# A change to a kernel

A Trainium2 kernel in Tile. Each change is traced through the code before it is run; then its result is given, and at the end why.

## The inputs

From the reference program:

~~~python
D_MODEL = 1024
BATCH = 1
SEQ = 1024
DEPTH = 1
PLE_DIM = 256
NORM_EPS = 1e-6
SSD_HEADS = 8
SSD_HEAD_DIM = 64
SSD_WIDTH = SSD_HEADS * SSD_HEAD_DIM
SSD_GROUPS = 2
SSD_STATE = 128
SSD_CONV = 4
SSD_CHUNK = 128
SSD_CONV_CH = SSD_WIDTH + 2 * SSD_GROUPS * SSD_STATE
DIFF_HEADS = 4
DIFF_QK_DIM = 32
DIFF_V_DIM = 2 * DIFF_QK_DIM
DIFF_QK_WIDTH = DIFF_HEADS * 2 * DIFF_QK_DIM
DIFF_WIDTH = DIFF_HEADS * DIFF_V_DIM
Q_BLOCK = 128
REL_BUCKETS = 32
REL_MAX_DIST = 128
MLSTM_HEADS = 4
MLSTM_HEAD_DIM = 64
MLSTM_WIDTH = MLSTM_HEADS * MLSTM_HEAD_DIM
MLSTM_CHUNK = 128
MIX_WIDTH = SSD_WIDTH + DIFF_WIDTH + MLSTM_WIDTH
FFN_HIDDEN = 256 * (-(-(8 * D_MODEL) // (3 * 256)))
IN_SPLITS = (SSD_WIDTH, SSD_CONV_CH, SSD_HEADS,
             DIFF_QK_WIDTH, DIFF_QK_WIDTH, DIFF_WIDTH,
             MLSTM_WIDTH, MLSTM_WIDTH, MLSTM_WIDTH, MLSTM_WIDTH, MLSTM_HEADS, MLSTM_HEADS)
IN_COLS = sum(IN_SPLITS)
kernel_name = "hybrid_ssd_diffattn_mlstm_trunk"
~~~

The reference program's inputs, by name, type and shape:

~~~text
x: float32 [1, 1024, 1024]
p: float32 [1, 1, 1024, 256]
norm1_w: float32 [1, 1024]
w_in: float32 [1, 1024, 3344]
ssd_conv_w: float32 [1, 4, 1024]
ssd_conv_b: float32 [1, 1024]
ssd_dt_bias: float32 [1, 8]
ssd_a_log: float32 [1, 8]
ssd_d: float32 [1, 8]
ssd_norm_w: float32 [1, 512]
diff_lq1: float32 [1, 32]
diff_lk1: float32 [1, 32]
diff_lq2: float32 [1, 32]
diff_lk2: float32 [1, 32]
diff_norm_w: float32 [1, 64]
rel_bias: float32 [32, 4]
mlstm_i_bias: float32 [1, 4]
mlstm_f_bias: float32 [1, 4]
mlstm_norm_w: float32 [1, 256]
w_out: float32 [1, 1024, 1024]
norm2_w: float32 [1, 1024]
w_ffn_gate: float32 [1, 1024, 2816]
w_ffn_up: float32 [1, 1024, 2816]
w_ffn_down: float32 [1, 2816, 1024]
ple_gate_w: float32 [1, 1024, 1024]
ple_proj_w: float32 [1, 256, 1024]
final_norm_w: float32 [1024]
~~~

## The kernel

This version passes the check below. Parts that the changes do not touch are left out, as marked.

~~~python
import math
from contextlib import ExitStack, contextmanager
import numpy as np
import concourse.bass as bass
import concourse.tile as tile
from concourse import mybir
from concourse.masks import make_identity
from concourse._compat import with_exitstack
F32 = mybir.dt.float32
F32R = mybir.dt.float32r
AF = mybir.ActivationFunctionType
ALU = mybir.AluOpType
AX = mybir.AxisListType
PSUM = bass.MemoryType.PSUM
DRAM = bass.MemoryType.DRAM
P = 128
S = 1024
D = 1024
NT = S // P
KT = D // P
H2 = 512
EPS = 1e-6
FF = 2816
NF = FF // P
C_Z, C_XBC, C_DT, C_DQ, C_DK, C_DV = 0, 512, 1536, 1544, 1800, 2056
C_MQ, C_MK, C_MV, C_MO, C_MI = 2312, 2568, 2824, 3080, 3336
SMALL = 99
def layout(i):
# ... lines 29 to 37 left out
    tiles = [w[:, c:c + P] for c in c0]
# ... lines 39 to 46 left out
    def col(v, n):
        return np.asarray(v).reshape(n, P).T
    def row(v):
        return np.broadcast_to(np.asarray(v).reshape(1, -1), (P, np.asarray(v).size))
    cwt = np.asarray(i["ssd_conv_w"])[0].reshape(4, 8, P).transpose(2, 1, 0).reshape(P, 32)
    dsk = np.asarray(i["ssd_d"])[0].reshape(4, 2).T
    o["small"] = np.concatenate([
        cwt, col(i["ssd_conv_b"], 8), col(i["ssd_norm_w"], 4), col(i["mlstm_norm_w"], 2),
        np.tile(np.asarray(i["diff_norm_w"])[0], 2)[:, None], np.repeat(dsk, 64, axis=0),
# ... lines 56 to 67 left out
class InOrder:
    def __init__(self, tc, pe):
        self.tc, self.pe, self.last = tc, pe, None
    def _behind(self, ins):
        if self.last is not None:
            self.tc.add_manual_dep(ins.ins, self.last.name, mybir.DependencyInfo(
                mybir.DependencyClass.NoSync, mybir.DependencyReason.DATA), reason="program order")
        self.last = ins.ins
        return ins
    def matmul(self, *args, **kw):
        return self._behind(self.pe.matmul(*args, **kw))
    def transpose(self, *args, **kw):
        return self._behind(self.pe.transpose(*args, **kw))
    def dma_start(self, *args, **kw):
        return self._behind(self.pe.dma_start(*args, **kw))
@with_exitstack
def trunk(ctx: ExitStack, tc: tile.TileContext, a, out):
# ... lines 85 to 87 left out
    const = ctx.enter_context(tc.tile_pool(name="const", bufs=1))
    raw = ctx.enter_context(tc.tile_pool(name="raw", bufs=1))
    stream = ctx.enter_context(tc.tile_pool(name="stream", bufs=2))
    gp = ctx.enter_context(tc.tile_pool(name="gp", bufs=4))
    ymp = ctx.enter_context(tc.tile_pool(name="ymp", bufs=2))
    dram = ctx.enter_context(tc.tile_pool(name="dram", bufs=1, space=DRAM))
    def right(name, bufs=1):
        return tc.alloc_tile_pool(name=name, bufs=bufs, side="right", reuse_waits="tile")
    def left(name, bufs=1):
        return tc.alloc_tile_pool(name=name, bufs=bufs, side="left", reuse_waits="tile")
    def psum(name, bufs):
        return tc.alloc_tile_pool(name=name, bufs=bufs, space=PSUM, reuse_waits="tile")
    ident = const.tile([P, P], F32, name="ident")
    make_identity(nc, ident)
    ones = const.tile([P, P], F32, name="ones")
    pool.memset(ones, 1.0)
    tri = const.tile([P, P], F32, name="tri")
    pool.affine_select(tri, ones, pattern=[[1, P]], compare_op=ALU.is_ge, fill=0.0, base=0, channel_multiplier=-1)
    mhalf = const.tile([P, 16], F32, name="mhalf")
    pool.memset(mhalf, -0.5)
    def split(src, hi, lo, eng):
        act.copy(hi, src)
        eng.tensor_tensor(lo, src, hi.bitcast(F32), ALU.subtract)
    def load_split(src, hi, lo, eng, pl=None, bufs=1):
        r_ = (pl or raw).tile([P] + list(hi.shape)[1:], F32, tag="raw", name="raw", bufs=bufs)
        sync.dma_start(r_, src)
        split(r_, hi, lo, eng)
    def mm3_steps(ps, pairs):
        n = len(pairs)
        for i, (lh, ll, rh, rl) in enumerate(pairs):
            pe.matmul(ps, lh, rh, start=(i == 0), stop=False)
            pe.matmul(ps, lh, rl, start=False, stop=False)
            pe.matmul(ps, ll, rh, start=False, stop=(i == n - 1))
            yield
    def mm3(ps, pairs):
        for _ in mm3_steps(ps, pairs):
            pass
    up = left("up", 4)
    def parts(half, name):
        return [[up.tile([P, 4, H2], F32R, tag="AB"[half], name=f"{name}{half}{i}{j}") for j in range(2)]
                for i in range(2)]
    uT = [parts(half, "uT") for half in range(2)]
    def uh(half, k):
        return uT[half][0][k // 4][:, k % 4, :]
    def ul(half, k):
        return uT[half][1][k // 4][:, k % 4, :]
# ... lines 134 to 136 left out
    dv = p1pre.tile([P, NT, 256], F32, name="dv")
    p0 = right("p0", 1)
    arena = ymp.tile([P, 4 * H2], F32, tag="ym", name="arena")
    used = [0]
    def carve(parts_, *shape):
        n = math.prod(shape)
        v = arena[0:parts_, used[0]:used[0] + n]
        used[0] += n
        return v if len(shape) == 1 else v.rearrange(
            "p (a b) -> p a b", b=shape[1]) if len(shape) == 2 else v.rearrange(
            "p (a b c) -> p a b c", b=shape[1], c=shape[2])
    gt = carve(P, NT, 16)
    ps0 = psum("ps0", 2)
    GW = 272
    wdvh = p0.tile([P, KT, GW], F32R, name="wdvh")
    wdvl = p0.tile([P, KT, GW], F32R, name="wdvl")
    sm = const.tile([P, SMALL], F32, name="sm")
    lq = p0.tile([P, P], F32, name="lq")
    buckets = p0.tile([32, 388], F32, name="buckets")
# ... lines 156 to 168 left out
    def rstd(ps, n, width, pl, eps=None):
        ms = pl.tile([P, width], F32, tag=f"ms{width}", name="ms", bufs=1)
        if eps is None:
            dve.tensor_scalar(ms, ps, 1.0 / n, EPS, ALU.mult, ALU.add)
        else:
            dve.scalar_tensor_tensor(ms, ps, 1.0 / n, eps, ALU.mult, ALU.add)
        rs = pl.tile([P, width], F32, tag=f"rs{width}", name="rs", bufs=1)
        pool.tensor_tensor(rs, ms, mhalf[:, :width], ALU.pow)
        return rs
    def token_rstd(sq, ps, n, pl):
        nt = sq.shape[-1] // P
        for t in range(nt):
            pe.matmul(ps[:, t:t + 1], sq[:, t * P:(t + 1) * P], ones[:, 0:1], start=True, stop=True)
        return rstd(ps[:, 0:nt], n, nt, pl)
    def spread(rs, pb):
        for t in range(rs.shape[-1]):
            pe.transpose(pb[:, t * P:(t + 1) * P], rs[:, t:t + 1].to_broadcast([P, P]), ident)
    @contextmanager
    def late(n):
        tc.cur_priority += n
        yield
        tc.cur_priority -= n
    def w_tile():
        return stream.tile([P, 2, KT, P], F32R, tag="st8", name="w")
    def split_w(src, w):
        for k in range(0, KT, 2):
            split(src[:, k:k + 2], w[:, 0, k:k + 2], w[:, 1, k:k + 2], pool)
    def load_w(src):
        w = w_tile()
        r_ = raw.tile([P, KT, P], F32, tag="raw", name="raw")
        sync.dma_start(r_, src)
        split_w(r_, w)
        return w
    KS = ((5, 6), (4, 5))
    XQ = 4
    xt = [[gp.tile([P, 4, H2], F32, tag="g8", name="xt") for _ in range(2)] for _ in range(2)]
    def x_tokens(t0, n):
        half, c = t0 // H2, slice(t0 % H2, t0 % H2 + n)
        return [xt[half][k // 4][:, k % 4, c] for k in range(KT)]
    def load_x(t0, n):
        half, m = t0 // H2, H2 // n
        for k in range(0, KT, m):
            sync.dma_start(xt[half][k // 4][:, k % 4:k % 4 + m, t0 % H2:t0 % H2 + n],
                           x[k * P:(k + m) * P, t0:t0 + n].rearrange("(i p) s -> p i s", p=P))
    def x_squares(t0, n):
        v = x_tokens(t0, n)
        ssq = p0.tile([P, n], F32, tag="ssq", name="ssq", bufs=2)
        act.activation(ssq, v[0], AF.Square)
        for k in range(1, KT):
            sq = p0.tile([P, n], F32, tag="sq", name="sq", bufs=4)
            act.activation(sq, v[k], AF.Square)
            dve.tensor_tensor(ssq, ssq, sq, ALU.add)
        return token_rstd(ssq, ps0.tile([P, 4], F32, tag="st", name="st", bufs=1), D, p0)
    def norm1(t0, n, rs):
        half, c = t0 // H2, slice(t0 % H2, t0 % H2 + n)
        pb = ps0.tile([P, n], F32, tag="rb", name="rb", bufs=1)
        spread(rs, pb)
        for k, v in enumerate(x_tokens(t0, n)):
            un = p0.tile([P, n], F32, tag="un", name="un", bufs=3)
            dve.scalar_tensor_tensor(un, v, n1w[:, k:k + 1], pb, ALU.mult, ALU.mult)
            split(un, uh(half, k)[:, c], ul(half, k)[:, c], dve)
    warm = p0.tile([P, 1], F32, name="warm")
    act.activation(warm, ones[:, 0:1], AF.Exp)
    load_x(0, 256)
    sync.dma_start(sm, a["small"][:, 0:SMALL])
    wqk = ymp.tile([P, 2, KT, P], F32, tag="ym", name="wqk")
    wdv = []
    for kk in range(0, KT, 2):
        if kk == XQ:
            load_x(256, 256)
        sync.dma_start(wqk[:, :, kk:kk + 2], a["w_tiles"][0:2, :, kk:kk + 2].rearrange("t p k c -> p t k c"))
        w_ = p0.tile([P, 2, GW], F32, tag="wdv", name="wdv", bufs=4)
        sync.dma_start(w_, a["w_dvg"][:, kk:kk + 2, :])
        wdv.append(w_)
    sync.dma_start(buckets, a["buckets"])
    sync.dma_start(lq, a["small"][:, SMALL:SMALL + P])
    load_x(H2, H2)
    skew = dram.tile([4, P * 384], F32, name="skew")
    rows = dram.tile([4, 384], F32, name="rows")
    def bias_rows():
        pb = pj.tile([4, 384], F32, tag="pj", name="pb")
        pe.matmul(pb, rb, oh, start=True, stop=True)
        bs = p0.tile([4, 384], F32, name="bs")
        act.copy(bs, pb)
        sync.dma_start(rows, bs)
        sync.dma_start(skew.rearrange("h (p u) -> p h u", u=384), rows[None].to_broadcast([P, 4, 384]))
    rs0 = x_squares(0, 256)
    wq, wk = w_tile(), w_tile()
    for k in range(0, KT, 2):
        if k == 2:
            norm1(0, 256, rs0)
        ks_ = slice(k, k + 2)
        split(wqk[:, 0, ks_], wq[:, 0, ks_], wq[:, 1, ks_], pool)
        split(wqk[:, 1, ks_], wk[:, 0, ks_], wk[:, 1, ks_], pool)
        split(wdv[k // 2], wdvh[:, ks_], wdvl[:, ks_], pool)
    q_d = [dram.tile([P, 4, S], F32, name=f"q_d{i}") for i in range(2)]
    k_d = [dram.tile([P, 4, S], F32, name=f"k_d{i}") for i in range(2)]
    def qk_evac(dst, parts_, scale):
        def evac(ps, half):
            c = slice(half * H2, (half + 1) * H2)
            t_ = gp.tile([P, 4, H2], F32, tag="g8", name="qk")
            act.activation(t_[:, 0, :], ps, AF.Copy, scale=scale)
            dve.tensor_copy(t_[:, 1, :].bitcast(F32R), t_[:, 0, :])
            dve.tensor_tensor(t_[:, 2, :], t_[:, 0, :], t_[:, 1, :], ALU.subtract)
            for r, part in enumerate(parts_):
                sync.dma_start(dst[r * 32:(r + 1) * 32, :, c].rearrange("d m s -> (d m) s"), t_[:, 1 + part, :])
        return evac
    def q_evac(hp):
        return qk_evac(q_d[hp], (0, 0, 1, 1), -(32.0 ** -0.5))
    def k_evac(hp):
        return qk_evac(k_d[hp], (0, 1, 0, 1), 1.0)
    def proj_pairs(w, half):
        return [(w[:, 0, k, :], w[:, 1, k, :], uh(half, k), ul(half, k)) for k in range(KT)]
    def dv_steps(half, t, name):
        c = slice(t * P, (t + 1) * P)
        ps = ps0.tile([P, GW], F32, tag="pd", name=name, bufs=4)
        return ps, mm3_steps(ps, [(uh(half, k)[:, c], ul(half, k)[:, c], wdvh[:, k, :], wdvl[:, k, :])
                                  for k in range(KT)])
    def dv_evac(half, t, ps):
        act.copy(dv[:, 4 * half + t, :], ps[:, 0:256])
        dve.tensor_copy(gt[:, 4 * half + t, :], ps[:, 256:272])
    pq, pk = (pj.tile([P, H2], F32, tag="pj", name=n) for n in ("pq", "pk"))
    pds = []
    for t0 in (0, 256):
        c = slice(t0, t0 + 256)
        steps = [mm3_steps(ps[:, c], [(w[:, 0, k, :], w[:, 1, k, :], uh(0, k)[:, c], ul(0, k)[:, c]) for k in range(KT)])
                 for ps, w in ((pq, wq), (pk, wk))]
# ... lines 296 to 311 left out
    pq, pk = (pj.tile([P, H2], F32, tag="pj", name=n) for n in ("pq", "pk"))
    for _ in zip(mm3_steps(pq, proj_pairs(wq, 1)), mm3_steps(pk, proj_pairs(wk, 1))):
# ... lines 314 to 317 left out
        ps, st = dv_steps(1, t, "pd")
        for _ in st:
# ... lines 320 to 326 left out
    SCB = 3
    psa = psum("psa", 2)
    def projections():
        n, w = 0, None
        while True:
# ... lines 332 to 334 left out
            else:
                w = w or load_w(a["w_tiles"][i])
                nxt = None
                for half in range(2):
                    ps = pj.tile([P, H2], F32, tag="pj", name="pj")
                    for k, _ in enumerate(mm3_steps(ps, proj_pairs(w, half))):
                        if half == 0 and k == 3:
                            nxt = next_w(n)
                        if k == 3 and rest[0]:
                            rest[0]()
                        yield 0.64
# ... lines 346 to 350 left out
    def next_w(n):
        for i, _ in jobs[n + 1:]:
            if i is not None:
                return load_w(a["w_tiles"][i])
        return None
# ... lines 356 to 358 left out
    def fill(us):
        owed[0] += us
        while owed[0] > 0 and done[0] < len(jobs):
            step()
    def step():
        if not running:
            running.append(projections())
        owed[0] -= next(running[0])
    def finish(n):
        while done[0] < n:
            step()
        owed[0] = 0.0
        if rest[0]:
            rest[0]()
            rest[0] = None
    G = (4.0, 2.5, 3.0, 3.0, 2.5)
    nacs = const.tile([P, NT, 8], F32, name="nacs")
    dtv = const.tile([P, NT, 8], F32, name="dtv")
    dst = const.tile([P, NT, 8], F32, name="dst")
    cdec = const.tile([P, NT, 8], F32, name="cdec")
    rg = const.tile([P, NT, 4], F32, name="rg")
    es = const.tile([P, NT, 4], F32, name="es")
    em = const.tile([P, NT, 4], F32, name="em")
    nlam = const.tile([P, 1], F32, name="nlam")
    acs_d = dram.tile([64, P], F32, name="acs_d")
    nmx_d = dram.tile([32, P], F32, name="nmx_d")
    wi_d = dram.tile([32, P], F32, name="wi_d")
# ... lines 386 to 408 left out
    pcs = psa.tile([P, 2, NT, 12], F32, tag="pt", bufs=6 - SCB, name="pcs")
# ... lines 410 to 422 left out
    ptr = psa.tile([P, 2, P], F32, tag="pt", bufs=6 - SCB, name="ptr")
# ... lines 424 to 426 left out
    dve.tensor_copy(acsr, ptr[0:64, 0, :])
    sync.dma_start(acs_d, acsr)
    rr = carve(32, P)
    dve.tensor_copy(rr, ptr[0:32, 1, :])
# ... lines 431 to 433 left out
    psm = psa.tile([P, 4, 64], F32, tag="pt", bufs=6 - SCB, name="psm")
# ... lines 435 to 448 left out
    dve.tensor_scalar(nmx, cmx, mpc, -1.0, ALU.max, ALU.mult)
    sync.dma_start(nmx_d, nmx)
    wir = carve(32, P)
    act.activation(wir, nmx, AF.Exp, bias=mpc)
    sync.dma_start(wi_d, wir)
    nml = carve(32, P)
    dve.tensor_copy(nml, nmx[:, 127:128].to_broadcast([32, P]))
# ... lines 456 to 470 left out
    LATE = 600
    AW = 5
    L1, L2, L3 = 200, 0, -100
    R, F = (34, 42), (2.5, 0.8, 8.0)
    SF, ME, MF = (1.9, 1.9), 0.6, (2.2, 2.2, 2.2)
    bcg, xg = [], []
    def conv_job(i, dst_, j, d):
        prev = [None]
        def evac(ps, half):
            st = p1.tile([P, 3 + H2], F32, tag="cst", name="cst", bufs=2)
            if half == 0:
                pool.memset(st[:, 0:3], 0.0)
            else:
                pool.tensor_copy(st[:, 0:3], prev[0][:, H2:H2 + 3])
            act.copy(st[:, 3:], ps)
            prev[0] = st
            if not dst_:
                dst_.extend(gp.tile([P, 4, H2], F32, tag="g8", name="conv") for _ in range(2))
            o = dst_[half][:, d, :]
            act.activation(o, ps, AF.Identity, scale=cw[:, j, 3:4], bias=cb[:, j:j + 1])
            with late(L1):
                for i in range(3):
                    dve.scalar_tensor_tensor(o, st[:, i:i + H2], cw[:, j, i:i + 1], o, ALU.mult, ALU.add)
        return i, evac
    ym = [ymp.tile([P, 4, H2], F32, tag="ym", name=f"ym{i}") for i in range(2)]
    last_exp = [None]
    asum = const.tile([P, 2, 16], F32, name="asum")
    def attention(hp):
        tb = p1.tile([P, 1280], F32, tag="tb", name="tb", bufs=2)
        pool.memset(tb[:, 256:1024], 0.0)
        for hl, o in ((0, 1024), (1, 0)):
            sync.dma_start(tb[:, o:o + 256], skew[2 * hp + hl, 127:127 + P * 383]
                           .rearrange("(p u) -> p u", u=383)[:, 0:256])
            pool.affine_select(tb[:, o + P:o + 256], tb[:, o + P:o + 256], pattern=[[-1, P]],
                               compare_op=ALU.is_ge, fill=1e30, base=0, channel_multiplier=1)
        ks = {}
        def load_keys(i):
            ks[i] = p1.tile([P, 4, H2], F32R, tag="ks", name="ks", bufs=2)
            pool.dma_start(ks[i], k_d[hp][:, :, i * H2:(i + 1) * H2])
        for qb in (range(NT - 1, -1, -1) if hp == 0 else range(NT)):
# ... lines 511 to 514 left out
            q_ = p1.tile([P, 4, P], F32R, tag="qs", name="qs", bufs=2)
            pool.dma_start(q_, q_d[hp][:, :, qb * P:(qb + 1) * P])
            def col(hl, b, qb=qb):
                return b if hl == 0 or qb == 0 else (b - (qb - 1)) % (qb + 1)
            def runs(hl):
                o = []
                for b in range(qb + 1):
                    if o and col(hl, b) == o[-1][2] + o[-1][1] and col(hl, b) % 4 and b % 4:
                        o[-1][1] += 1
                    else:
                        o.append([b, 1, col(hl, b)])
                return o
            yield pair(hp, qb, q_, dict(ks), tb, col, [runs(hl) for hl in range(2)])
    def pair(hp, qb, q_, ks, tb, col, runs):
# ... lines 529 to 533 left out
        pv = psa.tile([P, P], F32, tag="pt", bufs=6 - SCB, name="pv")
        for b1 in range(0, qb + 1, 4):
            groups = [range(b0, min(b0 + 2, qb + 1)) for b0 in range(b1, min(b1 + 4, qb + 1), 2)]
            ts = []
            for g in groups:
                tp = psa.tile([P, 2, 2, P], F32, tag="pt", bufs=6 - SCB, name="tp")
# ... lines 540 to 543 left out
                t_ = zp.tile([P, 2, 2, P], F32, tag="t2", name="aT", bufs=3)
                with late(L3):
                    act.copy(t_[:, 0:len(g)], tp[:, 0:len(g)])
                ts.append(t_)
            yield
            for g, t_ in zip(groups, ts):
                for b in g:
                    for hl in range(2):
                        h = 2 * hp + hl
                        pe.matmul(pv[hl * 64:(hl + 1) * 64, :], dv[:, b, h * 64:(h + 1) * 64], t_[:, b % 2, hl, :],
                                  start=(b == 0), stop=(b == qb))
        act.copy(ym[qb // 4][:, hp, (qb % 4) * P:(qb % 4 + 1) * P], pv)
    def scores(hp, qb, hl, q_, ks, tb, runs, e):
        kl = (qb + 1) * P
        nm = p1.tile([P, 4], F32, tag="nm", name="nm", bufs=6)
        rs0 = asum[:, qb // 4, 4 * (qb % 4) + 2 * hp + hl:4 * (qb % 4) + 2 * hp + hl + 1]
        rs = p1.tile([P, 1], F32, tag="rs", name="rs", bufs=6)
        t_ = tb[:, 1280 - kl:1280] if hl == 0 else tb[:, 0:kl] if qb else tb[:, P:2 * P]
        for m in range(2):
            hm = 2 * hl + m
            if qb >= 4:
                em_ = p1.tile([P, S], F32, tag=f"e{m}", name="e", bufs=4 - 3 * m)
            elif m == 0:
                em_ = p1.tile([P, S], F32, tag="e0", name="e", bufs=4)
# ... lines 568 to 570 left out
            for c0 in range(0, qb + 1, 4):
                ps = psa.tile([P, H2], F32, tag="sc", name="sc", bufs=SCB)
                for b, n, c in runs:
                    if c // 4 == c0 // 4:
                        pe.matmul(ps[:, (c - c0) * P:(c - c0 + n) * P], q_[:, hm, :],
                                  ks[b // 4][:, hm, (b % 4) * P:(b % 4 + n) * P], start=True, stop=True)
                cc = slice(c0 * P, min(kl, (c0 + 4) * P))
                acc = nm[:, m + c0 // 2:m + c0 // 2 + 1]
                dve.tensor_tensor_reduce(em_[:, cc], ps[:, 0:cc.stop - cc.start], t_[:, cc], 1.0, low,
                                         ALU.add, ALU.min, acc)
                low = acc
# ... lines 582 to 586 left out
        with late(L2):
            rr_ = p1.tile([P, 1], F32, tag="rr", name="rr", bufs=6)
# ... lines 589 to 592 left out
    def run_attention():
# ... lines 594 to 597 left out
        for u in range(-1, len(order)):
            new = next(pairs, None)
            us = rate[order[u][0]] * (order[u][1] + AW) if u >= 0 else F[0]
            for part in range(4):
                if part == 3 and now:
                    next(now)
                if new:
                    next(new)
                fill(us)
                if part == 3 and now:
                    next(now, None)
                for _ in part == 0 and old or ():
                    pass
            old, now = now, new
        for _ in old:
# ... lines 613 to 616 left out
    finish(len(jobs))
    with tc.issue_after(last_exp[0].ins):
        for i in range(2):
            act.activation(bcg[i], bcg[i], AF.Silu)
# ... lines 621 to 627 left out
    mq = [p2.tile([P, 2, H2], F32, name=f"mq{i}") for i in range(2)]
    mk = [p2.tile([P, 2, H2], F32, name=f"mk{i}") for i in range(2)]
    v1 = p2.tile([P, NT, 4, 65], F32, name="v1")
    pool.memset(v1[:, :, :, 64:65], 1.0)
    def mx(shape, name):
        return psx.tile([P] + shape, F32, tag="mx", name=name)
    p2a = right("p2a", 1)
    def copy_job(i, dst_, j, scale):
        def evac(ps, half):
            act.activation(dst_[half][:, j, :], ps, AF.Copy, scale=scale)
        return i, evac
    def v_job(i, j):
        def evac(ps, half):
            st = zp.tile([P, H2], F32, tag="t2", name="vst", bufs=3)
            act.copy(st, ps)
            def by_token():
                tp = mx([4, P], "vtp")
                for b in range(4):
                    pe.transpose(tp[:, b, :], st[:, b * P:(b + 1) * P], ident)
                dve.tensor_copy(v1[:, 4 * half:4 * half + 4, 2 * j:2 * j + 2, 0:64],
                                tp.rearrange("p b (h e) -> p b h e", h=2))
            return by_token
        return i, evac
    state = [None, None]
    cst = [p2.tile([P, 4, 65], F32, name=f"cst{i}") for i in range(2)]
    for i in range(2):
        pool.memset(cst[i], 0.0)
    def ssd_chunk(c, g):
        half, cc = c // 4, slice((c % 4) * P, (c % 4 + 1) * P)
        hs = slice(4 * g, 4 * g + 4)
        xT = xg[half][:, 2 * g:2 * g + 2, cc]
        bT = bcg[half][:, g, cc]
        cT = bcg[half][:, 2 + g, cc]
        ar = p2a.tile([P, 4, P], F32, tag="ar", name="ar", bufs=3)
        sync.dma_start(ar, acs_d[c * 8 + 4 * g:c * 8 + 4 * g + 4, :].rearrange("(o h) l -> o h l", o=1)
                       .to_broadcast([P, 4, P]))
        dm = p2a.tile([P, 4, P], F32, tag="dm", name="dm", bufs=3)
# ... lines 665 to 669 left out
        cbm = p2a.tile([P, P], F32, tag="cbm", name="cbm", bufs=2)
# ... lines 671 to 675 left out
        xdt = p2a.tile([P, 4, 64], F32, tag="xdt", name="xdt", bufs=3)
# ... lines 677 to 680 left out
        if c < NT - 1:
            pb_ = mx([P], "pb_")
            pe.transpose(pb_, bT, ident)
            bn = p2a.tile([P, P], F32, tag="bn", name="bn", bufs=2)
            act.copy(bn, pb_)
            xds = p2a.tile([P, 4, 64], F32, tag="xds", name="xds", bufs=2)
            dve.tensor_tensor(xds, xdt, dst[:, c, hs, None].to_broadcast([P, 4, 64]), ALU.mult)
        yield
        py = mx([2, P], "py")
# ... lines 690 to 697 left out
        if c < NT - 1:
            pst = mx([4, 64], "pst")
            pe.matmul(pst, bn, xds, start=True, stop=True)
            new = p2a.tile([P, 4, 64], F32, tag="prev", name="prev", bufs=4)
# ... lines 702 to 712 left out
    def pipeline(units, lag, fills):
        units = list(units)
        n = len(units)
        for u in range(n + lag * (len(fills) - 1)):
            for i, us in enumerate(fills):
                if 0 <= u - lag * i < n:
                    next(units[u - lag * i])
                    fill(us)
    def mlstm_chunk(c):
        half, cc = c // 4, slice((c % 4) * P, (c % 4 + 1) * P)
        qT = mq[half][:, :, cc]
        kT = mk[half][:, :, cc]
        w = p2.tile([P, 4, P], F32, tag="w", name="w", bufs=2)
        sync.dma_start(w, nmx_d[c * 4:(c + 1) * 4, :].rearrange("(o h) l -> o h l", o=1).to_broadcast([P, 4, P]))
        pool.affine_select(w, w, pattern=[[0, 4], [1, P]], compare_op=ALU.is_ge, fill=-1e30, base=0,
                           channel_multiplier=-1)
        wi = p2.tile([P, 2, P], F32, tag="wi", name="wi", bufs=2)
        wsrc = wi_d[c * 4:(c + 1) * 4, :].rearrange("(j i) l -> i j l", i=2)
        for i in range(2):
            sync.dma_start(wi[i * 64:(i + 1) * 64], wsrc[i:i + 1].to_broadcast([64, 2, P]))
        for h in range(4):
            act.activation(w[:, h, :], w[:, h, :], AF.Exp, bias=rg[:, c, h:h + 1])
        wv = w.rearrange("p (j i) l -> p j i l", i=2)
        for i in range(2):
            r = slice(i * 64, (i + 1) * 64)
            pqk = mx([2, P], "pqk")
            for j in range(2):
# ... lines 740 to 744 left out
        if c > 0:
            qw = p2.tile([P, 2, P], F32, tag="qw", name="qw", bufs=2)
            pool.tensor_tensor(qw, qT, wi, ALU.mult)
        if c < NT - 1:
            ke = p2.tile([P, 4, 64], F32, tag="ke", name="ke", bufs=2)
# ... lines 750 to 759 left out
        if c < NT - 1:
# ... lines 761 to 766 left out
            for h in range(4):
                r = slice((h % 2) * 64, (h % 2 + 1) * 64)
                if c == 0:
                    dve.tensor_copy(new[r, h, :], pc[r, h // 2, :])
# ... lines 771 to 773 left out
        den = p2.tile([P, 4], F32, tag="den", name="den", bufs=2)
# ... lines 775 to 778 left out
        ht = p2.tile([P, 4, 64], F32, tag="ht", name="ht", bufs=2)
        dve.tensor_tensor(ht, pn[:, :, 0:64], den[:, :, None].to_broadcast([P, 4, 64]), ALU.mult)
        sq = p2.tile([P, 4, 64], F32, tag="hsq", name="hsq", bufs=1)
        dve.tensor_tensor(sq, ht, ht, ALU.mult)
        ss = p2.tile([P, 4], F32, tag="hss", name="hss", bufs=2)
# ... lines 784 to 786 left out
        yield
        ph = mx([2, P], "ph")
        for j in range(2):
            pe.transpose(ph[:, j, :], ht[:, 2 * j:2 * j + 2, :], ident)
        for j in range(2):
            act.activation(ym[half][:, 2 + j, cc], ph[:, j, :], AF.Copy, scale=mnw[:, j:j + 1])
        yield
    nj = len(jobs)
# ... lines 795 to 804 left out
    sel = const.tile([P, 2], F32, name="sel")
# ... lines 806 to 808 left out
    dnw8 = const.tile([P, 1], F32, name="dnw8")
    dve.tensor_scalar(dnw8, dnw, 1.0 - (0.8 - 0.6 * math.exp(0.0)), None, ALU.mult)
    def z_job(j):
        def evac(ps, half):
            zt = t2("zt")
            act.activation(zt, ps, AF.Tanh, scale=0.5)
            dve.scalar_tensor_tensor(zt, zt, 1.0, ps, ALU.add, ALU.mult)
            y = xg[half][:, j, :]
            dve.scalar_tensor_tensor(y, zt, 0.5, y, ALU.mult, ALU.mult)
        return 18 + j, evac
    og = {}
    def o_job(j):
        def evac(ps, half):
            og[half, j] = t2("og", "og", 4)
            act.activation(og[half, j], ps, AF.Tanh, scale=0.5)
            dve.tensor_scalar(og[half, j], og[half, j], 0.5, 0.5, ALU.mult, ALU.add)
            if j == 1:
                with late(LATE * half):
                    o_gate(half)
                    split_y(half, ym[half], 1)
        return 22 + j, evac
    def o_gate(half):
        for j in range(2):
            y = ym[half][:, 2 + j, :]
            dve.tensor_tensor(y, y, og[half, j], ALU.mult)
    def ms_tile():
        return psn.tile([P, H2], F32, tag="ms", name="ms", bufs=1)
    def attention_norm(half):
        ps = ms_tile()
        for j in range(2):
            sq = zp.tile([P, H2], F32, tag="t2", name="sq", bufs=3)
            act.activation(sq, ym[half][:, j, :], AF.Square)
            for t in range(4):
                pe.matmul(ps[:, 4 * t + 2 * j:4 * t + 2 * j + 2], sq[:, t * P:(t + 1) * P], sel, start=True, stop=True)
# ... lines 843 to 845 left out
        for j in range(2):
            rx = zp.tile([P, 4, 2, 64], F32, tag="t2", name="rx", bufs=3)
# ... lines 848 to 851 left out
            for t in range(4):
                pe.transpose(pb[:, t * P:(t + 1) * P], rx[:, t].rearrange("p i d -> p (i d)"), ident)
            o = ym[half][:, j, :]
            dve.scalar_tensor_tensor(o, o, dnw8, pb, ALU.mult, ALU.mult)
        yield
# ... lines 857 to 871 left out
    yT = [None, None]
    def split_y(half, src, i):
        if yT[half] is None:
            yT[half] = parts(half, "yT")
        for j in range(4):
            split(src[:, j, :], yT[half][0][i][:, j, :], yT[half][1][i][:, j, :], dve)
    ht_ = [[None, None], [None, None]]
    free8 = [(gp, "g8"), (gp, "g8"), (gp, "g8"), (ymp, "ym")]
    def load_h(half, jj):
        pl_, tg_ = free8[2 * half + jj]
        ht_[half][jj] = pl_.tile([P, 4, H2], F32, tag=tg_, name=f"h{half}{jj}")
        sync.dma_start(ht_[half][jj], x[jj * H2:(jj + 1) * H2, half * H2:(half + 1) * H2]
                       .rearrange("(i p) s -> p i s", p=P))
    p2c = right("p2c", 1)
    def t2(name, tag="t2", bufs=4):
        return p2c.tile([P, H2], F32, tag=tag, name=name, bufs=bufs)
# ... lines 888 to 890 left out
    def ssd_norm_job(half):
        return None, lambda: next(sn[half])
    def y_job(half):
        def ready():
            with late(LATE * half):
                next(sn[half])
                split_y(half, xg[half], 0)
        return None, ready
# ... lines 899 to 903 left out
    for u in range(NT + 2):
        for i, us in enumerate(MF):
            if 0 <= u - i < NT:
                next(chunks[u - i])
                fill(us)
        if u > 0 and extra:
            next(extra.pop(0))
            fill(ME)
# ... lines 912 to 917 left out
    for j in range(8):
        if j in (0, 7):
            w_ = stream.tile([P, 2, KT, P], F32R, tag="st8", name="wo")
            load_split(a["w_out"][j], w_[:, 0], w_[:, 1], dve)
        else:
            r_ = p3.tile([P, KT, P], F32, tag="raw", name="raw", bufs=3)
            sync.dma_start(r_, a["w_out"][j])
            w_ = p3.tile([P, 2, KT, P], F32R, name=f"wo{j}")
            split(r_, w_[:, 0], w_[:, 1], dve)
        wo.append(w_)
    pso = psum("pso", 1)
    def h(half, j):
        return ht_[half][j // 4][:, j % 4, :]
    h_d = [[dram.tile([P, 4, H2], F32, name=f"h_d{half}{jj}") for jj in range(2)] for half in range(2)]
    sq2 = {}
    def norm2(half, stat, wide):
        rs = token_rstd(sq2[half], stat(), D, const)
        yield
        pb = wide()
        spread(rs, pb)
        for k in range(8):
            dve.scalar_tensor_tensor(h(half, k), h(half, k), n2w[:, k:k + 1], pb, ALU.mult, ALU.mult)
            yield
    def block(pl, tag, name, bufs=4):
        return [pl.tile([P, 4, H2], F32R, tag=tag, name=name + x, bufs=bufs) for x in "hl"]
    def split_block(src, blk, k, eng):
        split(src, blk[0][:, k, :], blk[1][:, k, :], eng)
    B = {}
    for half in range(2):
        if half == 1:
            with late(LATE):
                for jj in range(2):
                    load_h(1, jj)
            n2 = norm2(0, ms_tile, lambda: pso.tile([P, H2], F32, tag="rb2", name="rb2", bufs=1))
        order = (0, 7, 1, 2, 3, 4, 5, 6)
        for j in order:
            ps = pso.tile([P, H2], F32, tag="po", name="po", bufs=3)
            mm3(ps, [(wo[j][:, 0, f], wo[j][:, 1, f], yT[half][0][f // 4][:, f % 4, :], yT[half][1][f // 4][:, f % 4, :])
                     for f in (0, 1, 2, 3, 4, 5, 6, 7)])
            dve.tensor_tensor(h(half, j), h(half, j), ps, ALU.add)
            if j == order[0]:
                ssq = zp.tile([P, H2], F32, tag="ssq", name="ssq", bufs=1)
                act.activation(ssq, h(half, j), AF.Square)
            else:
                sq = zp.tile([P, H2], F32, tag="t2", name="sq", bufs=3)
                act.activation(sq, h(half, j), AF.Square)
                pool.tensor_tensor(ssq, ssq, sq, ALU.add)
            act.dma_start(h_d[half][j // 4][:, j % 4, :], h(half, j))
            if half == 1 and j == order[0]:
                next(n2)
            if half == 1 and j == order[1]:
                B[1], B[2] = block(up, "A", "B11"), block(up, "A", "B21")
                for k, _ in enumerate(n2):
                    split_block(h(0, k), B[1 + k // 4], k % 4, dve)
        sq2[half] = ssq
    pso.release()
    psn.release()
    p3.release()
    pj.release()
    p4 = right("p4", 1)
    psf = psum("psf", 1)
    NP = NF // 2
    opd = {i: dram.tile([P, NP, H2], F32, name=f"opd{i}") for i in range(1, 8)}
    def sub(out_, x0, x1, eng=None):
        (eng or dve).tensor_tensor(out_, x0, x1, ALU.subtract)
    def w8_slots():
        yield gp, "g8", 4
        yield ymp, "ym", 2
        for _ in range(2):
            yield p4, "T", 6
        while True:
            for sl in ((gp, "g8", 4), (gp, "g8", 4), (gp, "g8", 4), (ymp, "ym", 2), (gp, "g8", 4), (ymp, "ym", 2)):
                yield sl
    slots = w8_slots()
    def w8(name):
        pl, tag, bufs = next(slots)
        return pl.tile([P, 2, 2, 4, P], F32R, tag=tag, name=name, bufs=bufs)
    A = {}
    def first_weights(f, sA):
        r_ = stream.tile([P, 2, KT, P], F32, tag="st8", name="rgu", bufs=2)
        sync.dma_start(r_, a["w_gu"][f])
        a11, a12, a21, a22 = r_[:, 0, 0:4], r_[:, 0, 4:8], r_[:, 1, 0:4], r_[:, 1, 4:8]
        def part(i, t, eng):
            A[f, i] = t
            return t[:, 0], t[:, 1], eng
        X, Y = w8("wX"), w8("wY")
        split(a11, *part(1, X[:, 1], dve))
        split(a12, *part(2, Y[:, 0], pool))
        yield
        dve.tensor_tensor(sA, a21, a22, ALU.add)
        split(sA, *part(5, X[:, 0], dve))
        yield
        sub(sA, sA, a11)
        split(sA, *part(6, Y[:, 1], dve))
        yield
        Z = w8("wZ")
        sub(sA, a12, sA)
        split(sA, *part(3, Z[:, 0], dve))
        yield
        sub(a11, a11, a21)
        split(a11, *part(7, Z[:, 1], pool))
        yield
        if f % 2 == 0:
            V[0] = w8("wV")
        split(a22, *part(4, V[0][:, f % 2], pool))
        yield
    V = [None]
    bank, kept = {}, {}
    def acc(ps, w, b, first, last):
        for k in range(4):
            pe.matmul(ps, w[:, 0, k, :], b[0][:, k, :], start=first and k == 0, stop=False, skip_group_check=True)
            pe.matmul(ps, w[:, 0, k, :], b[1][:, k, :], start=False, stop=False, skip_group_check=True)
            pe.matmul(ps, w[:, 1, k, :], b[0][:, k, :], start=False, stop=last and k == 3, skip_group_check=True)
    def keep(f, i, ps):
        pl, tag, bufs = (zp, "t2", 3) if i == 6 else (p4, "ot", 8)
        kept[f, i] = pl.tile([P, H2], F32, tag=tag, name=f"c{i}", bufs=bufs)
        act.copy(kept[f, i], ps)
    def product(f, i):
        store = pool if f >= NF - 2 else sync
        if i in (1, 2, 5):
            tag, bufs = {1: ("a", 3), 2: ("b", 2), 5: ("c", 3)}[i]
            bank[f, tag] = psf.tile([P, H2], F32, tag=tag, name=tag, bufs=bufs)
        ps = bank[f, {1: "a", 6: "a", 7: "a", 4: "a", 2: "b", 5: "c", 3: "c"}[i]]
        acc(ps, A[f, i], B[i], i in (1, 2, 5), i in (2, 3, 4))
        if i in (1, 5, 6):
            keep(f, i, ps)
        elif i in (2, 3):
            g = kept[f, 1 if i == 2 else 6]
            dve.tensor_tensor(g, g, ps, ALU.add)
            act.activation(g, g, AF.Silu)
        elif i == 7:
            u, g = kept[f, 5], kept[f, 6]
            dve.tensor_tensor(u, u, ps, ALU.add)
            dve.tensor_tensor(u, u, g, ALU.mult)
            if f % 2:
                store.dma_start(opd[3][:, f // 2, :], u)
            if f % 2 and f > 1:
                pair_sums(f, store)
        else:
            g = kept[f, 1]
            dve.tensor_tensor(g, g, ps, ALU.mult)
            store.dma_start(opd[1 + f % 2][:, f // 2, :], g)
            if f % 2:
                if f == 1:
                    pair_sums(f, store)
                sub(kept[f, 6], g, kept[f, 5])
                store.dma_start(opd[4][:, f // 2, :], kept[f, 6])
    def pair_sums(f, store):
        b11, b12, b22 = kept[f - 1, 1], kept[f - 1, 5], kept[f, 5]
        for t_, o, x0, x1 in ((5, b11, b12, b11), (7, b12, b22, b12), (6, b22, b22, b11)):
            sub(o, x0, x1)
            store.dma_start(opd[t_][:, f // 2, :], o)
    sA2 = raw.tile([P, 2, 4, P], F32, tag="raw", name="sA", bufs=1)
    fw = [first_weights(f, sA2[:, f]) for f in range(2)]
    def both(i):
        for f in range(2):
            product(f, i)
    for _ in range(3):
        for w_ in fw:
            next(w_)
    product(0, 1)
    wide = lambda: psf.tile([P, H2], F32, tag="c", name="rb2", bufs=3)
    n2 = norm2(1, wide, wide)
    next(n2)
    product(0, 2)
    B[5], B[3] = block(up, "B", "T1"), block(up, "B", "B22")
    for k in range(4):
        next(n2)
        sub(h(0, k), h(1, k), h(0, k))
        split_block(h(0, k), B[5], k, dve)
    product(1, 1)
    product(1, 2)
    both(5)
    B[6] = block(p4, "T", "T2", 6)
    for k in range(4):
        next(n2)
        sub(h(0, k), h(1, 4 + k), h(0, k))
        split_block(h(0, k), B[6], k, dve)
    both(6)
    for k in range(4):
        split_block(h(1, 4 + k), B[3], k, pool)
    for k in range(4):
        sub(h(0, 4 + k), h(0, 4 + k), h(0, k))
    for w_ in fw:
        next(w_)
    both(3)
    B[7] = block(p4, "T", "T3", 6)
    for k in range(4):
        sub(h(1, k), h(1, 4 + k), h(1, k))
        split_block(h(1, k), B[7], k, dve)
    for w_ in fw:
        next(w_)
    both(7)
    B[4] = block(p4, "T", "T4", 6)
    for k in range(4):
        split_block(h(0, 4 + k), B[4], k, dve)
    for w_ in fw:
        for _ in w_:
            pass
    last = [(0, 4), (1, 4)]
    for f in range(2, NF):
        sA = raw.tile([P, 4, P], F32, tag="raw", name="sA", bufs=1)
        for _ in first_weights(f, sA):
# ... lines 1121 to 1128 left out
    for fi in last:
        product(*fi)
    psf.release()
    p4.release()
    p4 = right("p4b", 1)
    psd = psum("psd", 1)
    w2 = a["w_down"].rearrange("(k i p) c -> i k p c", i=2, k=NP)
    ar = [up.tile([P, 2, 2, H2], F32, tag="BBAAAABB"[k], name="ar", bufs=4) if k < 8 else
          p4.tile([P, 2, 2, H2], F32, tag="ar", name="ar", bufs=3) for k in range(NP)]
    def load_a(i, k, eng):
        if i in (1, 2):
            eng.dma_start(ar[k][:, i - 1, 0], w2[i - 1, k, :, 0:H2])
        elif i == 5:
            eng.dma_start(ar[k][:, :, 1], w2[:, k, :, H2:].rearrange("i p c -> p i c"))
    def load_four(src, k0, pl, tag, eng):
        n = min(4, NP - k0)
        t_ = pl.tile([P, 4, H2], F32, tag=tag, name="four", bufs=2)
        eng.dma_start(t_[:, 0:n], src)
        return t_
    def units():
        while True:
            yield from [(gp, "g8", 4), (ymp, "ym", 2)] + [(p4, "u8", 3)] * 3
    unit_slots = [units()]
    def unit(i, k, b, a21):
        pl, tag, bufs = next(unit_slots[0])
        t_ = pl.tile([P, 2, 2, H2], F32R, tag=tag, name="un", bufs=bufs)
        a11, s_, a12, a22 = (ar[k][:, x, y] for x in range(2) for y in range(2))
# ... lines 1156 to 1161 left out
        elif i == 3:
            sub(s_, a12, s_)
        split({1: a11, 2: a12, 5: s_, 6: s_, 7: a11, 3: s_, 4: a22}[i], t_[:, 0, 0], t_[:, 0, 1], dve)
        split(b, t_[:, 1, 0], t_[:, 1, 1], dve)
        return t_
    pd = {}
    goal = {1: (0, 0), 2: (0, 0), 5: (1, 1), 6: (1, 0), 7: (1, 1), 3: (1, 0), 4: (0, 1)}
    loads = InOrder(tc, sync)
    came = {(1, 7): (0, 0), (2, 6): (1, 1), (5, 6): (1, 0), (7, 6): (0, 1)}
    for i in (1, 2, 5, 6, 7, 3, 4):
        tag = "a" if i in (1, 6, 7, 4) else "b"
        eng = loads
        if i == 1:
            pd["b"] = [psd.tile([P, H2], F32, tag="b", name="pd", bufs=4) for _ in range(4)]
        if i in (1, 5):
            pd[tag] = [psd.tile([P, H2], F32, tag=tag, name="pd", bufs=4) for _ in range(4)]
        if i == 4:
            unit_slots[0] = iter(lambda: (p4, "u8", 3), None)
        for k in range(NP):
            if k % 4 == 0:
                n = min(4, NP - k)
                bs = load_four(opd[i][:, k:k + n, :], k, *((p4, "wr") if i == 4 else (stream, "st8")), eng)
                as_ = load_four(w2[0, k:k + n, :, H2:].rearrange("k p c -> p k c"), k, p4, "wr", eng) if i == 7 else None
            load_a(i, k, eng)
            t_ = unit(i, k, bs[:, k % 4], as_ and as_[:, k % 4])
            for j in range(4):
                js = slice(j * P, (j + 1) * P)
                ps = pd[tag][j]
                pe.matmul(ps, t_[:, 0, 0, js], t_[:, 1, 0], start=i in (1, 2, 5) and k == 0, stop=False, skip_group_check=True)
                pe.matmul(ps, t_[:, 0, 0, js], t_[:, 1, 1], start=False, stop=False, skip_group_check=True)
                pe.matmul(ps, t_[:, 0, 1, js], t_[:, 1, 0], start=False, stop=i in (2, 3, 4) and k == NP - 1,
                          skip_group_check=True)
                if k == NP - 1:
# ... lines 1195 to 1197 left out
            if i == 1 and k == 6:
                for half in range(2):
                    for jj in range(2):
                        pl_, tg_ = free8[2 * half + jj]
                        ht_[half][jj] = pl_.tile([P, 4, H2], F32, tag=tg_, name=f"h{half}{jj}")
# ... lines 1203 to 1205 left out
            if i == 4 and k == 2:
                pr0 = raw.tile([P, 2, H2], F32, tag="raw", name="pr", bufs=1)
                sync.dma_start(pr0, p[:, H2:S].rearrange("(i p) s -> p i s", p=P))
                pp0 = ymp.tile([P, 2, 2, H2], F32R, tag="ym", name="pp0")
                ph_ = {H2: (pp0[:, 0], pp0[:, 1])}
                split(pr0, *ph_[H2], dve)
                wph, wpl = (stream.tile([P, 2, D], F32R, tag="st8", name=nm) for nm in ("wph", "wpl"))
                for kk in range(2):
                    load_split(a["ple_proj_w"][kk * P:(kk + 1) * P, :], wph[:, kk], wpl[:, kk], dve)
            if i == 4 and k == 5:
                wg = [gp.tile([P, 2, KT, P], F32R, tag="g8", name="wg")]
                load_split(a["ple_gate_w"][0], wg[0][:, 0], wg[0][:, 1], dve)
    psd.release()
    p4.release()
    p5 = right("p5", 1)
    pse = psum("pse", 1)
    def load_p(t0, n):
        pr = raw.tile([P, 2, n], F32, tag="raw", name="pr", bufs=1)
        sync.dma_start(pr, p[:, t0:t0 + n].rearrange("(i p) s -> p i s", p=P))
        return pr
    def split_p(t0, n, pr):
        pp_ = ymp.tile([P, 2, 2, n], F32R, tag="ym", name="pp_")
        ph_[t0] = (pp_[:, 0], pp_[:, 1])
        split(pr, *ph_[t0], dve)
    for j in range(1, 8):
        r_ = (raw if j % 2 else p5).tile([P, KT, P], F32, tag="raw", name="raw", bufs=1)
        sync.dma_start(r_, a["ple_gate_w"][j])
        wg.append(p5.tile([P, 2, KT, P], F32R, name=f"wg{j}"))
        split(r_, wg[j][:, 0], wg[j][:, 1], dve)
    hT = [None, None]
    for half in (1, 0):
        hT[half] = parts(half, "hT")
        with late(LATE * (1 - half)):
            for k in range(8):
                split(h(half, k), hT[half][0][k // 4][:, k % 4, :], hT[half][1][k // 4][:, k % 4, :], dve)
    groups = ((512, 512), (0, 256), (256, 256))
    def final_norm(t0, n, sums):
        half, cs = t0 // H2, slice(t0 % H2, t0 % H2 + n)
        nt = n // P
        ms = const.tile([P, nt], F32, tag=f"ms{nt}", name="ms", bufs=1)
        rs = const.tile([P, nt], F32, tag=f"rs{nt}", name="rs", bufs=1)
        for i, sq in enumerate(sums):
            st = pse.tile([P, 4], F32, tag="st", name="st", bufs=1)
# ... lines 1249 to 1251 left out
                dve.tensor_scalar(ms, st[:, 0:nt], 1.0 / D, EPS, ALU.mult, ALU.add)
            else:
                dve.scalar_tensor_tensor(ms, st[:, 0:nt], 1.0 / D, ms, ALU.mult, ALU.add)
        pool.tensor_tensor(rs, ms, mhalf[:, :nt], ALU.pow)
        yield
        pb = pse.tile([P, n], F32, tag="rb3", name="rb3", bufs=1)
        spread(rs, pb)
        for j in range(8):
            hj = h(half, j)[:, cs]
            dve.scalar_tensor_tensor(hj, hj, fnw[:, j:j + 1], pb, ALU.mult, ALU.mult)
            (act if t0 == 256 and j % 2 else sync).dma_start(out[j * P:(j + 1) * P, t0:t0 + n], hj)
        yield
    pend = None
    for t0, n in groups:
        half, cs = t0 // H2, slice(t0 % H2, t0 % H2 + n)
        last = t0 == 256
        if t0 != H2:
            split_p(t0, n, load_p(t0, n))
        ph, pl = ph_[t0]
        for j in range(8):
            js = slice(j * P, (j + 1) * P)
            pp = pse.tile([P, n], F32, tag="pp", name="pp", bufs=2)
            mm3(pp, [(wph[:, k, js], wpl[:, k, js], ph[:, k, :], pl[:, k, :]) for k in range(2)])
            pg = pse.tile([P, n], F32, tag="pg", name="pg", bufs=3)
            mm3(pg, [(wg[j][:, 0, k], wg[j][:, 1, k], hT[half][0][k // 4][:, k % 4, cs],
                      hT[half][1][k // 4][:, k % 4, cs]) for k in range(KT)])
            sg = zp.tile([P, n], F32, tag="t2", name="sg", bufs=3)
            act.activation(sg, pg, AF.Sigmoid)
            dve.tensor_tensor(sg, sg, pp, ALU.mult)
            hj = h(half, j)[:, cs]
            dve.tensor_tensor(hj, hj, sg, ALU.add)
            if j == 0:
                ssq = (p5 if t0 == 0 else zp).tile([P, n], F32, tag="ssq", name="ssq", bufs=1)
                act.activation(ssq, hj, AF.Square)
            else:
                sq = zp.tile([P, n], F32, tag="t2", name="sq", bufs=3)
                act.activation(sq, hj, AF.Square)
                if j < 7 or not last:
                    (dve if j == 7 else pool).tensor_tensor(ssq, ssq, sq, ALU.add)
            if j in (0, 1) and pend:
                next(pend)
        pend = final_norm(t0, n, [ssq, sq] if last else [ssq])
    for _ in pend:
        pass
    pse.release()
    p5.release()
    zp.release()
    up.release()
_INS = ["x", "p", "buckets", "w_dvg", "w_tiles", "w_out", "w_gu", "w_down",
        "ple_gate_w", "ple_proj_w", "small"]
def kernel(**inputs):
    import concourse.bacc as _bacc
# ... lines 1304 to 1308 left out
    for name in _INS:
        arr = laid[name]
        arrays[f"in_{name}_dram"] = arr
        args[name] = nc.dram_tensor(f"in_{name}_dram", arr.shape, mybir.dt.from_np(arr.dtype),
                                    kind="ExternalInput").ap()
    res = nc.dram_tensor("out_0_dram", (D, S), F32, kind="ExternalOutput").ap()
    with _tile.TileContext(nc) as tc:
        trunk(tc, args, res)
    r = _run(nc, [arrays], core_ids=[0])
    return np.ascontiguousarray(r.results[0]["out_0_dram"].T).reshape(1, S, D)
~~~

## The check

Each version is built for the chip and then run in the instruction-level simulator with its race detector on. The run must end, and the outputs must be finite and agree with the reference within bounds. A version can fail by a data race, a semaphore race, a deadlock, NaN or inf, wrong values, a read of memory that it has not written, or a refusal by the build. The simulator fills memory that was never written with NaN and refuses most reads of bytes that still belong to an earlier tile. Tile gives a tile its slot at its first write; tiles of one tag take their slots in the order in which the code first writes them, while other ready work may be reordered; a deadlock over slots is found when the kernel is built. The race detector takes semaphore waits and drains, with what follows from them, as order. Queue order serves between TensorE's matmuls and transposes, except in the row-tile case below; on another engine it does not order a compute instruction's write after an earlier compute instruction's read, whatever the distance. It also counts as data races, when nothing orders them, two engines on one PSUM bank and 32-partition quadrant, reads included; two matmuls from different row tiles of one tiling mode into one bank and quadrant; and two Pool instructions in which different Q7 cores both read or both write the same 16 partitions, the cores being counted from each operand's start partition. A wait on an engine's compute instruction covers its earlier compute instructions. Most reads of SBUF or PSUM bytes last written under another tensor's name are refused, padding included.

## Change 1, to the kernel above

~~~diff
--- before.py
+++ after.py
@@ -981,9 +981,7 @@
     def sub(out_, x0, x1, eng=None):
         (eng or dve).tensor_tensor(out_, x0, x1, ALU.subtract)
     def w8_slots():
-        yield gp, "g8", 4
-        yield ymp, "ym", 2
-        for _ in range(2):
+        for _ in range(4):
             yield p4, "T", 6
         while True:
             for sl in ((gp, "g8", 4), (gp, "g8", 4), (gp, "g8", 4), (ymp, "ym", 2), (gp, "g8", 4), (ymp, "ym", 2)):
@@ -1067,6 +1065,27 @@
         for t_, o, x0, x1 in ((5, b11, b12, b11), (7, b12, b22, b12), (6, b22, b22, b11)):
             sub(o, x0, x1)
             store.dma_start(opd[t_][:, f // 2, :], o)
+    pp_d = dram.tile([P, 4, H2], F32, name="pp_d")
+    def load_parts(src):
+        rs_ = [p4.tile([P, H2], F32, tag="ot", name="praw", bufs=8) for _ in range(2)]
+        for k, r_ in enumerate(rs_):
+            sync.dma_start(r_, src[k * P:(k + 1) * P, :])
+        return rs_
+    def parts_of(rs_, pl, tag, bufs, name):
+        t_ = pl.tile([P, 2, 2, H2], F32R, tag=tag, name=name, bufs=bufs)
+        for k, r_ in enumerate(rs_):
+            split(r_, t_[:, 0, k], t_[:, 1, k], dve)
+        return t_
+    emb = parts_of(load_parts(p[:, H2:S]), gp, "g8", 4, "emb")
+    wemb = parts_of(load_parts(a["ple_proj_w"][:, 0:H2]), ymp, "ym", 2, "wemb")
+    def embed(j):
+        ps = psf.tile([P, H2], F32, tag="b", name="pp", bufs=2)
+        js = slice(j * P, (j + 1) * P)
+        mm3(ps, [(wemb[:, 0, k, js], wemb[:, 1, k, js], emb[:, 0, k], emb[:, 1, k]) for k in range(2)])
+        o = p4.tile([P, H2], F32, tag="ot", name="ppo", bufs=8)
+        with late(-LATE):
+            act.copy(o, ps)
+        sync.dma_start(pp_d[:, j, :], o)
     sA2 = raw.tile([P, 2, 4, P], F32, tag="raw", name="sA", bufs=1)
     fw = [first_weights(f, sA2[:, f]) for f in range(2)]
     def both(i):
@@ -1087,7 +1106,10 @@
         split_block(h(0, k), B[5], k, dve)
     product(1, 1)
     product(1, 2)
+    embed(0)
     both(5)
+    for j in range(1, 4):
+        embed(j)
     B[6] = block(p4, "T", "T2", 6)
     for k in range(4):
         next(n2)
@@ -1270,8 +1292,12 @@
         ph, pl = ph_[t0]
         for j in range(8):
             js = slice(j * P, (j + 1) * P)
-            pp = pse.tile([P, n], F32, tag="pp", name="pp", bufs=2)
-            mm3(pp, [(wph[:, k, js], wpl[:, k, js], ph[:, k, :], pl[:, k, :]) for k in range(2)])
+            if t0 == H2 and j < 4:
+                pp = p5.tile([P, n], F32, tag="ppl", name="ppl", bufs=1)
+                sync.dma_start(pp, pp_d[:, j, :])
+            else:
+                pp = pse.tile([P, n], F32, tag="pp", name="pp", bufs=2)
+                mm3(pp, [(wph[:, k, js], wpl[:, k, js], ph[:, k, :], pl[:, k, :]) for k in range(2)])
             pg = pse.tile([P, n], F32, tag="pg", name="pg", bufs=3)
             mm3(pg, [(wg[j][:, 0, k], wg[j][:, 1, k], hT[half][0][k // 4][:, k % 4, cs],
                       hT[half][1][k // 4][:, k % 4, cs]) for k in range(KT)])
~~~

### Trace

1. The diff, hunk by hunk.
 - `w8_slots`: the first four weight tiles all come from `p4` tag `"T"` (6 slots) instead of one `gp` `"g8"`, one `ymp` `"ym"` and two `"T"`.
 - New `pp_d` in DRAM, `load_parts`, `parts_of`, `embed`. `emb` goes to `g8`, `wemb` to `ym`, `praw` and `ppo` to `p4` `"ot"` (8 slots), `embed`'s PSUM tile to `psf` tag `"b"` (2 banks).
 - `embed(0)` runs before `both(5)`, `embed(1..3)` after it.
 - The last stage: for `t0 == H2 and j < 4`, `pp` is a `p5` tile `"ppl"` loaded from `pp_d` rather than a matmul result.

2. Who now holds the `"T"` slots? The first `next` on each generator runs `X, Y = w8("wX"), w8("wY")`, so the writes go X0, Y0, X1, Y1: four slots. `B[6] = block(p4, "T", "T2", 6)` takes two more, making 6 of 6. `B[7]` then needs two freed, and `B[4]` two more. Is that a cycle? X0 holds A[0,1] and A[0,5]; Y0 holds A[0,2] and A[0,6]. Their readers are product(0,1), (0,2), (0,5), (0,6), all written before `B[7]`, and they need only B[1], B[2], B[5], B[6]. X1 and Y1 are read by products (1,1), (1,2), (1,5), (1,6), also before. So B7 gets the first pair freed, B4 the second. B6, B7 and B4 then stay for all later f, and no later request for `"T"` is printed, since the `while True` part of `w8_slots` gives only `g8` and `ym`. No cycle here.

3. Is there a `g8` slot for `emb` and a `ym` slot for `wemb`? `free8` puts three h tiles in `g8` (4 slots) and one in `ym` (2 slots), so one of each is left. Before the change X0 and Y0 took exactly these, at nearly the same point in the code. The later requests: Z0 and Z1 from `g8` at the fourth `next`, V from `g8` at the last. Z0 can take the slot of `emb`, whose last reader is embed(3), written before both(6) and so before Z0. Z1 can take h(0,0..3)'s slot, whose last read is `sub(h(0, 4 + k), h(0, 4 + k), h(0, k))`, just ahead of that `next`. V follows `B[7]`, after which h(1,0..3) is dead. The first `ym` request of f = 2 follows wemb's last read. The sequence after the first four is unchanged.

4. Can the `"ot"` slots run out? In order of first write: praw ×4, kept[0,1], kept[1,1], ppo0, kept[0,5], kept[1,5], ppo1, ppo2, ppo3. The praw tiles end with their `split` calls, which need only the loads and the slots of step 3. After that at most 4 kept + 4 ppo = 8 are live, exactly `bufs=8`. Each ppo is freed by its own store to `pp_d`, which needs no data but its copy's. f = 2 then finds four slots free. Does `late(-LATE)` upset this? It only lowers the priority number of the `act.copy`. First writes within one tag keep code order, so ppo1 still follows kept[1,5]. A negative lateness is already in use as `L3 = -100`. No wait on a later instruction arises.

5. PSUM tag `"b"`. bank[0,"b"] and bank[1,"b"] are opened and closed within product(f,2), since 2 is in both `(1, 2, 5)` and `(2, 3, 4)`, and are freed by the DVE add into kept[f,1]. embed(0) takes the first freed, embed(1..3) alternate, each freed by its ACT copy. The tiles total 3 + 2 + 3 = 8 banks, as before. Could embed's `start` clear a group still open? The Trainium skill's PSUM page says a first matmul clears the written-bits over its whole 2 KiB bank in the quadrants it writes. Here the tile is a full bank of its own, [128, 512] fp32, so open groups in `"a"` and `"c"` banks are untouched. All operands span 128 partitions, so no second row tile enters.

6. Operands of `embed`. `wemb[:, 0, k, js]` is F32R [128,128], `emb[:, 0, k]` is F32R [128,512], and the order (lh, ll, rh, rl) matches `mm3`. `parts_of` writes hi and lo for k = 0 and 1, so all 8 KiB of each tile are written before being read. `p[:, H2:S]` has 256 rows (the later `pr0` load views it as `(i p) s` with two blocks), and rows k·128 to k·128+127 are in range. `ple_proj_w` columns 0:512 cover js for j = 0..3.

7. Are the values the same ones? The removed product was `wph[:, k, js]` with `ph_[H2]`, that is, tokens 512 to 1023 and columns j·128 onwards. embed(j) forms the same three-term sum with the same split. `pp_d[:, j, :]` is stored and loaded under the same index. For j ≥ 4 and the other two groups `wph` and `ph` are still made and used.

8. The trip through DRAM. `pp_d` is a tile of the `dram` pool, so the load in the last stage is a read after a tracked write, as with `opd`. The DMA page of the Trainium skill warns that a shared queue does not order two such DMAs; here the order comes from Tile's wait on the store, so the warning is met. All four j are written, each over 128 × 512.

9. Space in `p5`. Seven `wg` of 8192 bytes = 57344; raw 4096; ssq [P,256] 1024; new `ppl` 2048: 64512 bytes. `p4b` on the same side held u8 3 × 8192 + ar 3 × 8192 + wr 2 × 8192 = 65536 with the same outer pools open. So the 2 KiB extra still fits beneath an extent that built.

10. `ppl` has one slot. Load j+1 waits for `dve.tensor_tensor(sg, sg, pp, ALU.mult)` of j, which depends on pg and the sigmoid of j only. That is serial but acyclic. The operand moves from PSUM to SBUF; both inputs of this DVE op now start at partition 0, in one quadrant, so the VectorE hang clause for inputs in different quadrants does not apply. `final_norm` is partly left out, but nothing in it touches `ppl` or `pp_d` in the printed lines.

11. Weighing. The riskiest new accesses are B[7] and B[4] into `"T"` slots that still hold the first weights. They close because `both(6)`, the last reader of X and Y, stands before `B[7] = block(p4, "T", "T3", 6)`. The exact fit of 8 `"ot"` slots closes through the store after each copy. No fault was found at any place, so a pass is expected.

Verdict before the run: it passes the check (chance of passing: 88 in 100).

### Result

The version passed the check.

## Why change 1 passed

A near version deadlocked:

~~~text
DeadlockException: Deadlock detected!
Tile ppl_10147 (needed by I-10148, InstDMACopy from kernel.py::1297) is waiting for a slot of tag 'ym' of pool 'ymp' (bufs=2); all of that tag's slots are held by h11_8703, pp0_9902.
Tile pr_10778 (needed by I-10779, InstDMACopy from kernel.py::1246) is waiting for a slot of tag 'raw' of pool 'raw' (bufs=1); all of that tag's slots are held by pr_10432.
Tile pg_10322 (needed by I-10323, InstMatmult from kernel.py::78) is waiting for a slot of tag 'pg' (without tag= or offset=, a tile's tag is its name) of pool 'pse' (bufs=3); all of that tag's slots are held by pg_10212, pg_10244, pg_10283.
[cut]
~~~

From that version to this one:

~~~diff
--- before.py
+++ after.py
@@ -1293,9 +1293,7 @@
         for j in range(8):
             js = slice(j * P, (j + 1) * P)
-            if t0 == H2 and j == 0:
-                ppl = ymp.tile([P, 4, n], F32, tag="ym", name="ppl")
-                sync.dma_start(ppl, pp_d)
             if t0 == H2 and j < 4:
-                pp = ppl[:, j, :]
+                pp = p5.tile([P, n], F32, tag="ppl", name="ppl", bufs=1)
+                sync.dma_start(pp, pp_d[:, j, :])
             else:
                 pp = pse.tile([P, n], F32, tag="pp", name="pp", bufs=2)
~~~

The easiest place to break is the slot that the reloaded `pp` needs in the last stage. Here it is `p5.tile([P, n], F32, tag="ppl", name="ppl", bufs=1)`: its tag has no other users. Load j+1 waits only for the multiply of j to release the slot, and that multiply needs nothing from a later j.

The near version took the tile from `ymp`, tag `"ym"`, bufs=2. Its message shows both slots held by `h11_8703` and `pp0_9902`. `h11` holds `h(1, 4)` to `h(1, 7)`, read until the first group's `final_norm`, which runs during the second group. `pp0` is `ph_[H2]`, still read by `mm3(pp, ...)` for j = 4 to 7 of the same group. The first multiply, `sg` by `pp`, waits for `ppl_10147`, so `sg` tiles stay held, sigmoids stall, and `pg_10322` finds its three banks held. The two `"pp"` banks likewise cannot recycle, so the last reads of `pp0` likely never run. `ppl` thus waits for a tile whose readers wait for `ppl`. `pr_10778` is likely a consequence.

The rule comes from the message and the code: a slot is freed only after its tile's last access, here a read. Tile found this while building, so no program of the near version existed.

The trace in hindsight. Step 10 decided it: one `"ppl"` slot of its own, recycled by the multiply of each j. The final step ranked `B[7]` and `B[4]` in `"T"` as riskiest; the near run shows the home of `ppl` was more fragile.

One false step: step 10 says the multiply "depends on pg and the sigmoid of j only". It also reads `pp`, so it waits for its own load from `pp_d`. The chain stays acyclic.

Step 9 recounts: 57344 + 4096 + 1024 + 2048 = 64512, under 65536. Steps 2 to 5 recount: six `"T"`, eight `"ot"`, eight banks.

Step 2 partly rests on left-out lines of the f loop; step 10 on `final_norm`. The pass settles slot doubts in the build; chip behaviour is not run.

To carry over. When a change gives a new tile a slot in a shared tag, list that tag's current holders and their last accesses, and, if they hold all of its slots, check that at least one holder has no access that needs, directly, through slots of other tags or through an order between instructions (a tag's first writes, `InOrder`), the new tile's own writer or consumer.
